# A change to a kernel

A Trainium2 kernel in raw Bass. Each change is traced through the code before it is run; then its result is given, and at the end why.

## The inputs

From the reference program:

~~~python
D_MODEL = 1024
BATCH = 1
SEQ = 512
DEPTH = 2
MLA_HEADS = 4
MLA_Q_LORA = 384
MLA_KV_LORA = 256
MLA_NOPE_DIM = 128
MLA_ROPE_DIM = 64
MLA_V_DIM = 128
MLA_WIDTH = MLA_HEADS * MLA_V_DIM
ROPE_THETA = 10000.0
Q_BLOCK = 128
MLSTM_HEADS = 4
MLSTM_HEAD_DIM = 64
MLSTM_WIDTH = MLSTM_HEADS * MLSTM_HEAD_DIM
MLSTM_CONV = 5
MLSTM_CHUNK = 64
FNET_GROUPS = 4
FNET_GROUP_DIM = 64
FNET_WIDTH = FNET_GROUPS * FNET_GROUP_DIM
MIX_WIDTH = MLA_WIDTH + MLSTM_WIDTH + FNET_WIDTH
IN_SPLITS = (MLA_Q_LORA, MLA_KV_LORA, MLA_ROPE_DIM, MLSTM_WIDTH, MLSTM_WIDTH, MLSTM_WIDTH, 4 * MLSTM_HEADS, FNET_WIDTH)
D_IN = MLA_Q_LORA + MLA_KV_LORA + MLA_ROPE_DIM + 3 * MLSTM_WIDTH + 4 * MLSTM_HEADS + FNET_WIDTH
D_FF = 2816
PLE_DIM = 256
EPS = 1e-6
HEAD_DIM = 64
A_Q_HEADS = 8
A_KV_HEADS = 2
WINDOW = 128
ROPE_DIM = HEAD_DIM // 4
ROPE_THETA_2 = 500000.0
B_HEADS = 4
B_DK = 64
B_DV = 64
C_HEADS = 4
C_DK = 64
C_DV = 64
CONV_WIDTH = 4
CHUNK = 64
C_CONV_CH = C_HEADS * (2 * C_DK + C_DV)
def setup_inputs(seed=0):
    out = dict(first_inputs(seed))
    for name, value in second_inputs(seed + 1).items():
        if name != "x":
            out[name + "_2"] = value
    return out
def setup_inputs(seed=0):
    import zlib
    import numpy as np
    out = dict(_drawn_inputs(seed))
    spreads = {}
    factors = {'ffn1_norm': 4.462,
     'mix_norm': 2.796,
     'mla_q_norm': 8.0,
     'mla_kv_norm': 8.0,
     'mlstm_conv_b': 2.794,
     'mlstm_i_bias': 8.0,
     'mlstm_head_norm': 8.0,
     'mlstm_skip': 8.0,
     'fnet_b': 3.896,
     'ffn2_norm': 5.568,
     'ple_gate_norm': 8.0,
     'ple_post_norm': 4.555,
     'norm_mix_2': 2.685,
     'attn_q_norm_2': 8.0,
     'attn_k_norm_2': 8.0,
     'attn_sinks_2': 200.0,
     'hgrn_out_norm_2': 7.925,
     'gdn_a_log_2': 3.366,
     'gdn_out_norm_2': 7.901,
     'norm_ffn_2': 5.479}
    for name, (base, spread) in spreads.items():
        noise = np.random.default_rng([zlib.crc32(name.encode()), seed]).standard_normal(out[name].shape)
        drawn = base * np.exp(spread * noise) if base else spread * noise
        out[name] = __import__('jax').numpy.asarray(drawn.astype(out[name].dtype))
    for name, factor in factors.items():
        out[name] = (out[name] * factor).astype(out[name].dtype)
    return out
~~~

## The kernel

This version passes the check below. Parts that the changes do not touch are left out, as marked.

~~~python
import math
from contextlib import ExitStack
import numpy as np
import concourse.bass as bass
from concourse import mybir
F32 = mybir.dt.float32
F32R = mybir.dt.float32r
I32 = mybir.dt.int32
ALU = mybir.AluOpType
ACT = mybir.ActivationFunctionType
AX = mybir.AxisListType
P = 128
S = 512
ST = S // P
D = 1024
# ... lines 16 to 19 left out
HD = 64
H = 4
# ... lines 22 to 104 left out
        dst, base = (second, common) if name in BLOCK2 else (first, 0)
# ... lines 106 to 123 left out
def program(nc, t, where, ctx):
    def sb(name, shape, dt=F32):
        return ctx.enter_context(nc.sbuf_tensor(name, shape, dt))
# ... lines 127 to 131 left out
    R = sb("stream_rstd", [P, S])
# ... lines 133 to 146 left out
    ps = [ctx.enter_context(nc.psum_tensor(f"ps{i}", [P, S], F32)) for i in range(8)]
    V, A, T, G = nc.vector, nc.scalar, nc.tensor, nc.gpsimd
    RAW, HL, CW = 3, 4, DT * P
# ... lines 150 to 154 left out
    HD_AT, X_AT = 0, SPLIT
    HL_AT = X_AT + SPLIT
    SPARE_AT = HL_AT + 2 * HL * CW
    REST_AT = SPARE_AT + SPARE
# ... lines 159 to 213 left out
        def done(self, ins):
            self.tick(ins)
            self.eng.wait_ge(self.sem, self.count)
# ... lines 217 to 231 left out
    def C(name, rows=None, a=0, b=None):
        at, width, r = where[name]
        return cst[0:(rows or r), at + a:at + (width if b is None else b)]
# ... lines 235 to 240 left out
    def col(l, table, name, k=0, rows=P):
        at, width = table[name]
        src = parg if table is cg else par1[:, l, :] if table is c1 else par2[:, l, :]
# ... lines 244 to 250 left out
    def split_products(bank, lhs_hi, lhs_lo, rhs_hi, rhs_lo, kt, before=None, first=True, last=True):
        for k in range(kt):
            if before:
                before(k)
            T.matmul(bank, lhs_hi(k), rhs_hi(k), start=(first and k == 0), stop=False)
            T.matmul(bank, lhs_hi(k), rhs_lo(k), start=False, stop=False)
            mm = T.matmul(bank, lhs_lo(k), rhs_hi(k), start=False, stop=(last and k == kt - 1))
        return mm
# ... lines 259 to 272 left out
        for _ in range(count):
# ... lines 274 to 278 left out
    class Ring:
        def __init__(self, items):
# ... lines 281 to 283 left out
            self.landed = [ctx.enter_context(nc.semaphore(f"w_landed{b}")) for b in range(RAW)]
# ... lines 285 to 299 left out
        def load(self, sp, n):
            if n >= len(self.items):
                return
            src, size = self.items[n]
# ... lines 304 to 487 left out
        def __init__(self, st, name, src, dst, gains, width, space, bank, lhs=None):
# ... lines 489 to 660 left out
                st.sem(f"a{l}{half}_{n}") for n in ("landed", "scaled", "added", "used", "folded", "summed")]
# ... lines 662 to 702 left out
    class Embed:
# ... lines 704 to 721 left out
        def act(self, act, n):
            for j in range(DT):
# ... lines 724 to 728 left out
                act.wait_ge(self.copied, j + 1)
# ... lines 730 to 732 left out
        def act_root(self, act):
            act.wait_ge(self.sums, 1)
            A.activation(e_rstd, ps[7][:, :], ACT.Sqrt, scale=1.0 / D, bias=C("eps")).then_inc(self.rooted, 1)
# ... lines 736 to 750 left out
    class FeedForward:
# ... lines 752 to 774 left out
        def pe(self, pe):
            n = self.n0
            for c, (t0, nt) in enumerate(CHUNKS):
                for j in range(t0, t0 + nt):
# ... lines 779 to 782 left out
                    for a in range(2 if j else 0):
# ... lines 784 to 786 left out
                        split_products(ps[2 * (j % 2) + a][:, :], ring.tile(ring.hi, n), ring.tile(ring.lo, n),
# ... lines 788 to 794 left out
                for o in range(DT):
# ... lines 796 to 800 left out
                    split_products(ps[4 + o % 2][:, :], ring.tile(ring.hi, n), ring.tile(ring.lo, n),
# ... lines 802 to 841 left out
        def dve(self, dve):
            n = self.n0
            for c, (t0, nt) in enumerate(CHUNKS):
                for j in range(t0, t0 + nt):
# ... lines 846 to 849 left out
                    V.tensor_tensor(gn[:, j % 2, :], ps[2 * (j % 2)][:, :], R[:, :], ALU.mult).then_inc(self.gate_read, 1)
# ... lines 851 to 858 left out
                    V.tensor_tensor(self.hid.lo[:, j - t0, :], hf[:, j % 2, :], self.hid.hi[:, j - t0, :].bitcast(F32),
                                    ALU.subtract).then_inc(self.hid_ready, 1)
# ... lines 861 to 910 left out
    class LateMlstm(LateHeads):
# ... lines 912 to 920 left out
        def dve_output(self, dve, low):
# ... lines 922 to 927 left out
            for p in range(2):
                dve.wait_ge(self.gate_ready, p + 1)
                dve.wait_ge(self.skipped, p + 1)
                V.tensor_tensor(yv[:, 4 + p, :], self.src[:, p, :], self.mo[:, p, :], ALU.mult).then_inc(self.ready, 1)
            for p in range(2):
                low(dve, 6 + p)
    class LateDelta(LateHeads):
# ... lines 935 to 942 left out
        def dve_output(self, dve, low):
            for c in range(4):
                self.norms.dve_scale(dve, c, (0, 1, 6, 7)[c])
                dve.wait_ge(self.norms.ready, c + 1)
                V.tensor_tensor(yv[:, 4 + c, :], self.norms.x[c], self.gates[c], ALU.mult).then_inc(self.ready, 1)
# ... lines 948 to 950 left out
    class ProjectOut:
        AHEAD = 4
        BANKS = (4, 5, 2, 3, 4, 5, 4, 5)
        def __init__(self, st, emit, late, gates=None):
# ... lines 955 to 987 left out
        def act_high(self, act, i):
            A.activation(ys.hi[:, self.order[i], :], yv[:, self.order[i], :], ACT.Copy).then_inc(self.high, 1)
# ... lines 990 to 1011 left out
        def dve_low(self, dve, i):
            k = self.order[i]
            dve.wait_ge(self.high, i + 1)
            V.tensor_tensor(ys.lo[:, k, :], yv[:, k, :], ys.hi[:, k, :].bitcast(F32), ALU.subtract).then_inc(self.low, 1)
# ... lines 1016 to 1034 left out
    class GateEmbed:
        BANKS = (0, 1, 4, 5, 4, 5, 4, 5)
# ... lines 1037 to 1044 left out
        def pe(self, pe):
# ... lines 1046 to 1048 left out
            for j in range(2, DT):
# ... lines 1050 to 1053 left out
                split_products(ps[self.BANKS[j]][:, :], ring.tile(ring.hi, n), ring.tile(ring.lo, n),
# ... lines 1055 to 1072 left out
        def dve(self, dve):
            for j in range(DT):
# ... lines 1075 to 1078 left out
                V.tensor_tensor(gn[:, j % 2, :], ps[self.BANKS[j]][:, :], R[:, :], ALU.mult).then_inc(self.read, 1)
# ... lines 1080 to 1089 left out
    class FinalShift(ShiftEmit):
# ... lines 1091 to 1104 left out
        def act(self, act, k):
            if k == 0:
                act.wait_ge(self.weights, 2)
            A.activation(sq[:, k % 2, :], h[:, k, :], ACT.Square, scale=final_w[:, k:k + 1]).then_inc(self.squares, 1)
# ... lines 1109 to 1113 left out
    class FinalNorm:
# ... lines 1115 to 1117 left out
        def act(self, act, j):
# ... lines 1119 to 1125 left out
            if j == 9:
                act.wait_ge(self.summed, 1)
                A.activation(rope_tmp, ps[5][:, :], ACT.Sqrt, scale=1.0 / D, bias=C("eps")).then_inc(self.rooted, 1)
# ... lines 1129 to 1162 left out
    class Project:
        def __init__(self, st, x, source, count, width):
# ... lines 1165 to 1167 left out
            self.copied, self.row_sums, self.row_rooted, self.rows_inverted = [
                st.sem("in_" + n) for n in ("copied", "row_sums", "row_rooted", "rows_inverted")]
            self.spread = st.sem("in_spread")
        def pe(self, pe):
            paired_products(pe, self.x, self.n0, (ps[0][:, :], ps[1][:, :]), self.source.tile_wait(pe))
            self.norm.pe(pe)
            for j in range(2, self.count):
                n = self.n0 + j
                ring.ready(pe, n)
                if j >= 4:
                    pe.wait_ge(self.copied, j - 3)
                split_products(ps[j % 4][:, :], ring.tile(ring.hi, n), ring.tile(ring.lo, n),
                               lambda k: self.x.hi[:, k, :], lambda k: self.x.lo[:, k, :], DT).then_inc(ring.used, 1)
                if j == 2:
                    pe.wait_ge(self.copied, 1)
# ... lines 1183 to 1221 left out
    class Project1(Project):
# ... lines 1223 to 1236 left out
        def sp(self, sp):
            y, cq, ckv, kr, mx, mo, gi, gf, vz, uq, ukv = self.m
            for i in range(self.count + 4):
                ring.load(sp, self.n0 + i + RAW)
            sp.wait_ge(self.copied, 1)
# ... lines 1242 to 1258 left out
        def act(self, act):
            y, cq, ckv, kr, mx, mo, gi, gf, vz, uq, ukv = self.m
            for j in range(self.count + 4):
# ... lines 1262 to 1266 left out
                if j == 4:
                    act.wait_ge(self.copied, 3)
                    self.nq.square(act)
                if j == 6:
                    act.wait_ge(self.copied, 5)
# ... lines 1272 to 1283 left out
        def dve(self, dve):
            y, cq, ckv, kr, mx, mo, gi, gf, vz, uq, ukv = self.m
            dst = [cq[:, 0, :], cq[:, 1, :], cq[:, 2, :], ckv[:, 0, :], ckv[:, 1, :], mx[:, 0, 2:2 + S], mx[:, 1, 2:2 + S],
                   mo[:, 0, :], mo[:, 1, :], kr_tmp]
            for j in range(self.count):
# ... lines 1289 to 1298 left out
                V.tensor_tensor(dst[j], ps[j % 4][:, :], R[:, :], ALU.mult).then_inc(self.spread if j == 9 else self.copied, 1)
# ... lines 1300 to 1317 left out
    def mixer1_buffers():
# ... lines 1319 to 1321 left out
        gi, gf = m.get(S), m.get(S)
# ... lines 1323 to 1331 left out
        return (yv, cq, ckv, kr, mx, mo, gi, gf, vz, uq, ukv), (part, spec, second, dft, fw, thr, m_rows)
# ... lines 1333 to 1340 left out
    def mlstm_buffers(sp_):
        low = work_space()[0]
        conv, xc = low.get(2, S), low.get(2, S)
        qk = low.get(2, 2, S)
        ws = sp_.get(2, 2, P)
        absf, soft, lf, F, a, M = [sp_.get(S) for _ in range(6)]
        rows_a, rows_m, rows_t = sp_.get(S), sp_.get(S), sp_.get(S)
        acol = sp_.get(ST, 36)
        return conv, xc, qk, ws, absf, soft, lf, F, a, M, rows_a, rows_m, rows_t, acol
# ... lines 1350 to 1352 left out
    def mixer1(l, m, work, spectrum):
        part, spec, second, dft, fw, thr, m_rows = spectrum
        y, cq, ckv, kr, mx, mo, gi, gf, vz, uq, ukv = m
        sp_ = work.copy()
        conv, xc, qk, ws, absf, soft, lf, F, a, M, rows_a, rows_m, rows_t, acol = mlstm_buffers(sp_)
        cqn, ckvn = cq, ckv
        first_zone = Space(sp_.at, 10 * S)
        qn, qr = sp_.get(H, S), sp_.get(2, S)
        kn_at = sp_.at
        kn = sp_.get(H, S)
        second_zone = Space(sp_.at, 11 * S)
        vn = sp_.get(ST, S)
# ... lines 1365 to 1373 left out
        ukv_hi = aliased(f"ukv_hi{l}", [P, 2, 2 * S], split_at + 6 * S)
        ckv_hi = aliased(f"ckv_hi{l}", [P, 2, S], HD_AT)
        uq_lo = aliased(f"uq_lo{l}", [P, 3, 768], uq_at)
        cq_lo = aliased(f"cq_lo{l}", [P, 3, S], kn_at)
        ukv_lo = aliased(f"ukv_lo{l}", [P, 2, 2 * S], ukv_at)
        ckv_lo = aliased(f"ckv_lo{l}", [P, 2, S], REST_AT + 3 * S)
        top, nmax, total, inv = sp_.get(16), sp_.get(16), sp_.get(16), sp_.get(16)
# ... lines 1381 to 1387 stand in the diff
        qks = [first_zone.get(2, ST, S), second_zone.get(2, ST, S)]
        dens, nums = [first_zone.get(S), second[:, 0, :]], [first_zone.get(S), second[:, 1, :]]
        hsum = conv
        m_of = [soft, lf, F, a, M] + [m_rows[:, i, :] for i in range(3)]
# ... lines 1392 to 1400 left out
        last_pieces = [(slice(3 * P, S), 29), (slice(2 * P, 3 * P), 30), (slice(P, 2 * P), 31), (slice(0, P), 32)]
# ... lines 1402 to 1404 left out
        MID = S // 2
        def head(a_, p, e, cols):
            return qk[64 * e:64 * e + 64, a_, p, cols]
        def span(g, j):
            return slice(j * P, S) if groups[g][1] == 0 else slice(0, (j + 1) * P)
        def own_span(g, j):
            return slice(j * P, (j + 1) * P) if g >= 4 else span(g, j)
        def others(g, j):
            return slice(0, 0) if g < 4 else slice((j + 1) * P, S) if groups[g][1] == 0 else slice(0, j * P)
        with Stage() as st:
            done, copied = st.sem("done"), st.sem("copied")
# ... lines 1416 to 1419 left out
            landed, conv_ready, xc_ready, zeroed = st.sem("landed"), st.sem("conv_ready"), st.sem("xc_ready"), st.sem("zeroed")
            gate_in, gate_out, rows_ready, cols_done = (st.sem("gate_in"), st.sem("gate_out"), st.sem("rows_ready"),
                                                        st.sem("cols_done"))
# ... lines 1423 to 1433 left out
            def _(sp):
                sp.dma_start(ws.rearrange("p a b m -> p (a b m)"), t["mqk"][l, :, :]).then_inc(landed, 16)
                sp.wait_ge(rows_ready, 3)
                sp.dma_start(t["rows"][0, :, :], rows_m[0:36, :]).then_inc(rows_stored, 16)
                sp.dma_start(t["rows"][1, :, :], rows_t[0:36, :]).then_inc(rows_stored, 16)
                sp.wait_ge(rows_stored, 32)
                for g, dst in enumerate((soft, lf, F, a, M)):
                    r = mlstm_row(g)
                    sp.dma_start(dst, t["rows"][0, r:r + 1, :].partition_broadcast(P)).then_inc(m_spread, 16)
                sp.wait_ge(copied, 14)
# ... lines 1444 to 1453 left out
            def fourier(pe, f):
                if f < 8:
                    j, k = divmod(f, 4)
                elif f < 16:
# ... lines 1458 to 1461 left out
                bank = ps[4 if j % 2 else 7]
# ... lines 1463 to 1468 left out
                if j < 2:
                    mm = T.matmul(bank[:, :], vz[:, k, 384 + c * P:384 + (c + 1) * P], dft[:, k, :], start=(k == 0), stop=(k == 3))
                elif j < 4:
                    src = part[:, c, MID + 1:S] if k % 2 else part[:, c, 1:MID] if k else part[:, c, 0:MID + 1]
                    dst = bank[:, MID + 1:S] if k >= 2 else bank[:, 1:MID] if k else bank[:, 0:MID + 1]
                    lhs = C("dft_c") if k % 2 == 0 else C("dft_n") if k == 3 else C("dft_s")
                    mm = T.matmul(dst, lhs, src, start=(k % 2 == 0), stop=(k % 2 == 1))
                else:
                    mm = T.matmul(bank[:, :], fw[:, c, :], spec[:, c, :], start=True, stop=True)
                if f in (3, 7, 11, 15, 16, 17):
                    mm.then_inc(dft_done, 1)
            def fourier_copy(act, j):
                act.wait_ge(dft_done, j + 1)
                bank, c = ps[4 if j % 2 else 7], j % 2
                if j < 2:
                    ins = A.activation(part[:, c, :], bank[:, :], ACT.Copy)
                elif j < 4:
                    A.activation(spec[:, c, 0:MID + 1], bank[:, 0:MID + 1], ACT.Copy)
                    ins = A.activation(spec[:, c, MID + 1:S], bank[:, S - 1:MID:-1], ACT.Copy)
                else:
                    ins = A.activation(y[:, 6 + c, :], bank[:, :], ACT.Identity, bias=col(l, c1, "fnet_b", c))
                ins.then_inc(dft_copied, 1)
            def scores(pe, m):
# ... lines 1492 to 1494 left out
                elif m < 4:
                    pe.wait_ge(exp_ready, 2 * NP)
                else:
                    pe.wait_ge(qk_copied, m - 3 if m < 6 else m - 1)
                T.matmul(score_bank(m)[:, :], head(1, p, hh, slice(jj * P, (jj + 1) * P)), head(0, p, hh, slice(0, S)),
                         start=True, stop=True).then_inc(qk_done, 1)
# ... lines 1501 to 1506 stand in the diff
                    if i >= 4:
                        pe.wait_ge(copied, i - 3)
                    bank = ps[i % 4][:, :]
                    if i == 2:
                        pe.wait_ge(uq_low, 1)
                        pe.wait_ge(cq_low, 3)
# ... lines 1513 to 1553 stand in the diff
                            hd = 2 * (n // ST) + f
# ... lines 1555 to 1560 stand in the diff
                    if n >= 2:
# ... lines 1562 to 1567 stand in the diff
                            hd = 2 * (u // ST) + f
                            mm = products(ps[4 + f][:, q], lambda k: vn[:, k, hd * P:(hd + 1) * P], lambda k: pT[:, u % 2, f, k, :], ST)
                        mm.then_inc(y_ready, 1)
                    if n == NP:
                        scores(pe, 2)
                        scores(pe, 3)
                    if 1 <= n <= NP:
                        for f in range(2):
                            g = 2 * (n - 1) + f
# ... lines 1577 to 1582 stand in the diff
                    if n == NP:
                        scores(pe, 4)
                        scores(pe, 5)
                for s_, (g, j) in enumerate(steps):
                    p, d, e = groups[g]
# ... lines 1588 to 1596 left out
                    if k == 0:
                        if q == 1:
                            pe.wait_ge(y_copied, 4)
                        elif q == 2:
                            pe.wait_ge(qk_copied, 16)
                        elif q == 3:
# ... lines 1603 to 1606 left out
                    if g == len(groups) - 1:
                        if k == 0:
                            pe.wait_ge(evacuated, 2 * q)
                        upto = slice(j * P, (j + 1) * P)
                        for i in range(ST - 1, j - 1, -1):
                            mm = T.matmul(ps[last_banks[j]][:, upto], vz[:, i, at:at + P], wgt[:, ST - 1 - i, upto],
                                          start=(i == ST - 1), stop=(i == j))
                    else:
# ... lines 1615 to 1620 stand in the diff
                own, rest = own_span(g, j), others(g, j)
                ins = A.activation(wgt[:, s_ % 4, own], wgt[:, s_ % 4, own], ACT.Exp)
                if rest.start < rest.stop:
                    rc = mlstm_row(g)
                    ins = A.activation(wgt[:, s_ % 4, rest], m_of[g][:, rest], ACT.Exp, bias=acol[:, j, rc:rc + 1])
                ins.then_inc(decay_ready, 1)
            def evacuate(act, q, e):
# ... lines 1628 to 1630 left out
                top, bottom = slice(0, HD), slice(HD, P)
                dst, of = (top, (top, bottom)) if e == 0 else (bottom, (bottom, top))
                A.activation(nums[q % 2][dst, :], sums(q, e)[of[0], :], ACT.Copy)
                A.activation(dens[q % 2][dst, :], sums(q, e)[of[1], :], ACT.Abs).then_inc(evacuated, 1)
            def evacuate_last(act, i):
                q = NQ - 1
                cols, count = last_pieces[i]
                act.wait_ge(used, count)
                bank = ps[(0, 1, 6, 3)[i]]
                A.activation(nums[q % 2][HD:P, cols], bank[HD:P, cols], ACT.Copy)
                A.activation(dens[q % 2][HD:P, cols], bank[0:HD, cols], ACT.Abs).then_inc(evacuated, 1)
            @st.block.scalar
            def _(act):
                A.activation(uq_hi[:, :, :], uq[:, :, 0:S], ACT.Copy).then_inc(uq_high, 1)
                for k in range(3):
                    A.activation(cq_hi[:, k, :], cq[:, k, :], ACT.Copy).then_inc(cq_high, 1)
                for k in range(2):
                    A.activation(ckv_hi[:, k, :], ckv[:, k, :], ACT.Copy).then_inc(ckv_high, 1)
                for k in range(2):
                    A.activation(ukv_hi[:, k, :], ukv[:, k, :], ACT.Copy).then_inc(ukv_high, 1)
                for i, j in enumerate(ORDER):
                    if i == 2:
                        act.wait_ge(gate_in, 1)
# ... lines 1654 to 1677 stand in the diff
                            A.activation(y[:, f, :], ps[4 + f][:, :], ACT.Copy).then_inc(y_copied, 1)
                    for f in range(2):
                        g, u = 2 * n + f, unit(n, f)
                        act.wait_ge(negmax_ready, g + 1)
                        if n >= 2:
# ... lines 1683 to 1688 stand in the diff
                    decay(act, s_)
                act.wait_ge(y_ready, NP)
                for f in range(2):
                    A.activation(y[:, 2 + f, :], ps[4 + f][:, :], ACT.Copy).then_inc(y_copied, 1)
                for s_, (g, j) in enumerate(steps):
# ... lines 1694 to 1709 left out
            def bound(dve, order, q):
                dve.wait_ge(evacuated, 2 * q + 2)
                dve.wait_ge(t_spread, 128)
                V.tensor_tensor(dens[q % 2], dens[q % 2], thr[:, q, :], ALU.max).then_inc(bounded, 1)
# ... lines 1714 to 1719 stand in the diff
                if s_ == 0:
                    dve.wait_ge(m_spread, 128)
                    dve.wait_ge(copied, 19)
                if s_ >= 4:
                    dve.wait_ge(used, s_ - 3)
                rc = mlstm_row(g)
                V.tensor_scalar(wgt[:, s_ % 4, r], m_of[g][:, r], acol[:, j, rc:rc + 1], 0.0, ALU.add, ALU.min) \
                 .then_inc(arg_ready, 1)
            @st.block.vector
            def _(dve):
                order = Order(dve, st.sem("dve_order"))
                R = slice(0, 36)
                dve.wait_ge(uq_high, 1)
                V.tensor_tensor(uq_lo[:, :, 0:S], uq[:, :, 0:S], uq_hi[:, :, :].bitcast(F32), ALU.subtract).then_inc(uq_low, 1)
                for k in range(3):
                    dve.wait_ge(cq_high, k + 1)
                    V.tensor_tensor(cq_lo[:, k, :], cq[:, k, :], cq_hi[:, k, :].bitcast(F32), ALU.subtract).then_inc(cq_low, 1)
                V.scalar_tensor_tensor(out=absf[R, :], in0=gf[R, :], scalar=-1.0, in1=gf[R, :], op0=ALU.mult, op1=ALU.max).then_inc(gate_in, 1)
                for k in range(2):
                    dve.wait_ge(ckv_high, k + 1)
                    V.tensor_tensor(ckv_lo[:, k, :], ckv[:, k, :], ckv_hi[:, k, :].bitcast(F32), ALU.subtract).then_inc(ckv_low, 1)
                for k in range(2):
                    dve.wait_ge(ukv_high, k + 1)
                    V.tensor_tensor(ukv_lo[:, k, :], ukv[:, k, :], ukv_hi[:, k, :].bitcast(F32), ALU.subtract).then_inc(ukv_low, 1)
# ... lines 1744 to 1749 left out
                        if k < 4:
                            order.done(ins)
                    ins.then_inc(conv_ready, 1)
                for r in range(3):
# ... lines 1754 to 1774 stand in the diff
                            g = 2 * (n - 2) + f
                            dve.wait_ge(pT_ready, g + 1)
                            V.tensor_copy(pT[:, n % 2, f, :, :],
                                          ps[2 + f][:, :].rearrange("p (k q) -> p k q", k=ST)).then_inc(pT_copied, 1)
# ... lines 1779 to 1784 left out
                    if n < NP:
                        for f in range(2):
                            g, u = 2 * n + f, unit(n, f)
                            dve.wait_ge(scores_ready, g + 1)
# ... lines 1789 to 1794 stand in the diff
                for s_ in range(len(steps) + 1):
                    if EARLY <= s_ < len(steps):
                        argument(dve, s_)
                    if s_ >= 1:
# ... lines 1799 to 1805 left out
                    q, i = divmod(s_, 2 * ST)
                    if 1 <= q < NQ and i == 2:
                        bound(dve, order, q - 1)
                    if 1 <= q < NQ and 3 <= i <= 6:
                        invert(dve, q - 1, slice((i - 3) * PIECE, (i - 2) * PIECE))
                q = NQ - 1
                for i, (cols, _) in enumerate(last_pieces):
                    den, num = dens[q % 2][:, cols], nums[q % 2][:, cols]
                    dve.wait_ge(evacuated, 2 * q + 2 + i)
                    V.tensor_tensor(den, den, thr[:, q, cols], ALU.max).then_inc(bounded, 1)
# ... lines 1816 to 1820 left out
                    V.tensor_tensor(hsum[:, 1, cols], hsum[:, 1, cols], num, ALU.add)
            @st.block.gpsimd
            def _(pool):
                order = Order(pool, st.sem("pool_order"))
                for s_, (g, j) in enumerate(steps):
# ... lines 1826 to 1829 left out
                    q, i = divmod(s_, 2 * ST)
                    if q and i == 2 * ST - 1:
                        q -= 1
                        p, d = divmod(q, 2)
# ... lines 1834 to 1840 left out
        return hsum, xc, mo
    def mixer2_buffers():
# ... lines 1843 to 1849 left out
        vn = m.get(ST, 384)
        return aq, ak, bq, bf, bg, cx, cgt, cb, ca, vn, m
    aq, ak, bq, bf, bg, cx, cgt, cb, ca, vn, slack = mixer2_buffers()
# ... lines 1853 to 1869 left out
    class HeadNorms:
# ... lines 1871 to 1906 left out
        def dve_invert(self, dve, cols=slice(0, S)):
            dve.wait_ge(self.rooted, self.norms_before + 1)
            V.reciprocal(self.rstd[self.rows, cols], self.root[self.rows, cols]).then_inc(self.inverted, 1)
        def pe_spread(self, pe, r, bank, pieces=1):
# ... lines 1911 to 1918 left out
    class Project2(Project):
        def __init__(self, st, l, x, source, late, final=None):
# ... lines 1921 to 1928 left out
            self.g_in, self.g_out, self.rows_ready = st.sem("g_in"), st.sem("g_out"), st.sem("rows_ready")
            self.cols_done, self.cols_ready, self.eg_done, self.eg_ready = [
                st.sem(s) for s in ("cols_done", "cols_ready", "eg_done", "eg_ready")]
# ... lines 1932 to 1941 left out
        def pool(self, pool):
            order = Order(pool, self.conv_order)
            for c in range(4, 6):
                w_ = lambda k: col(self.l, c2, "conv_w", 4 * c + k)
                pool.wait_ge(self.copied, c + 1)
# ... lines 1947 to 1954 left out
        def pe_after(self, pe, j):
# ... lines 1956 to 1959 left out
            if j == 10:
                pe.wait_ge(self.rows_ready, 1)
# ... lines 1962 to 1964 left out
                mm.then_inc(self.cols_done, 1)
# ... lines 1966 to 1994 left out
        def act_after(self, act, j):
# ... lines 1996 to 2001 left out
            if j == 7:
                act.wait_ge(self.copied, 7)
                A.activation(rowc[R4, :], rowc[R4, :], ACT.Sigmoid).then_inc(self.g_out, 1)
                A.activation(nega[R4, 0:1], col(l, c2, "a_log", 0, 4), ACT.Exp).then_inc(self.g_out, 1)
                A.activation(rowg[R4, :], rowg[R4, :], ACT.Identity, bias=col(l, c2, "dt_bias", 0, 4)).then_inc(self.g_out, 1)
            if j == 8:
                act.wait_ge(self.g_in, 1)
                A.activation(head_root[R4, :], head_root[R4, :], ACT.Exp, scale=-1.0).then_inc(self.g_out, 1)
# ... lines 2010 to 2014 left out
            if j == 10:
                act.wait_ge(self.rows_ready, 1)
                self.l2.act_root(act)
                act.wait_ge(self.cols_done, 1)
                A.activation(dcols.rearrange("p j c -> p (j c)"), ps[7][:, 0:ST * 68], ACT.Copy).then_inc(self.cols_ready, 1)
                act.wait_ge(self.cols_ready, 1)
                A.activation(ecol[:, :, 0:4], dcols[:, :, 32:36], ACT.Exp).then_inc(self.cols_ready, 1)
                A.activation(ecol[:, :, 4:8], dcols[:, :, 64:68], ACT.Exp).then_inc(self.cols_ready, 1)
                act.wait_ge(self.conv, 6)
                for c in range(2):
                    act.wait_ge(self.eg_done, c + 1)
                    A.activation(eGB[:, c, :], ps[4 + c][:, :], ACT.Exp).then_inc(self.eg_ready, 1)
            if j == 12:
                act.wait_ge(self.copied, 12)
# ... lines 2029 to 2034 left out
            if j == 14:
                act.wait_ge(self.f_in, 1)
                A.activation(flat(taps), flat(taps), ACT.Exp, scale=-1.0).then_inc(self.f_out, 1)
                act.wait_ge(self.f_out, 1)
                A.activation(flat(taps), flat(taps), ACT.Ln, bias=C("one")).then_inc(self.f_out, 1)
            if j == 20:
                act.wait_ge(self.f_in, 2)
                A.activation(flat(taps), flat(taps), ACT.Exp).then_inc(self.f_out, 1)
                act.wait_ge(self.f_out, 3)
                A.activation(flat(taps), flat(taps), ACT.Ln, bias=C("one")).then_inc(self.f_out, 1)
                A.activation(flat(bf), flat(bf), ACT.Sigmoid, scale=-1.0).then_inc(self.f_out, 1)
        def dve_after(self, dve, j):
# ... lines 2047 to 2053 left out
            if j < 4:
                w_ = lambda k: col(self.l, c2, "conv_w", 4 * j + k)
                dve.wait_ge(self.copied, j + 1)
# ... lines 2057 to 2065 left out
            if j == 9:
# ... lines 2067 to 2073 left out
                V.tensor_tensor(chunks(rowc[64:68, :]), gv[:, :, P - 1:P].to_broadcast([4, ST, P]), gv, ALU.subtract) \
                 .then_inc(self.rows_ready, 1)
# ... lines 2076 to 2082 left out
            if j == 13:
# ... lines 2084 to 2086 left out
                dve.wait_ge(self.copied, 14)
# ... lines 2088 to 2130 left out
        def dve(self, dve):
            for j in range(self.count):
# ... lines 2133 to 2139 left out
                if j != 6:
                    V.tensor_tensor(self.dst[j], ps[j % 4][:, :], R[:, :], ALU.mult).then_inc(self.copied, 1)
                else:
                    V.tensor_tensor(cb[0:4, :], ps[j % 4][0:4, :], R[0:4, :], ALU.mult)
                    V.tensor_tensor(ca[0:4, :], ps[j % 4][32:36, :], R[32:36, :], ALU.mult).then_inc(self.copied, 1)
# ... lines 2145 to 2158 left out
    def mixer2(l):
# ... lines 2160 to 2201 left out
        with Stage() as st:
# ... lines 2203 to 2223 left out
            zeroed, ws_done, v_ready, s_done, s_ready = (st.sem("zeroed"), st.sem("ws_done"), st.sem("v_ready"), st.sem("s_done"),
# ... lines 2225 to 2276 left out
            def window_act(act):
                for m in range(11):
                    g = m - 2
                    def copy(half):
                        act.wait_ge(pT_ready, 2 * g + half + 1)
                        A.activation(pT[g % 2][half], ps[2][:, :], ACT.Copy).then_inc(pT_copied, 1)
# ... lines 2283 to 2295 left out
                    if m == 8:
                        act.wait_ge(negmax_ready, 9)
                        A.activation(w_esink, w_esink, ACT.Exp).then_inc(exp_ready, 1)
                    if m >= 3:
                        n = m - 3
                        j, p = units[n]
                        cols = slice(2 * p * P, (2 * p + 2) * P)
                        act.wait_ge(y_ready, n + 1)
                        A.activation(yv[:, j, cols], ps[3][:, cols], ACT.Copy).then_inc(y_copied, 1)
                    if 0 <= g < 8:
                        copy(1)
                    if m == 10:
                        act.wait_ge(inv_turned, 1)
                        A.activation(inv_rows, ps[2][0:8, :], ACT.Copy).then_inc(inv_rows_ready, 1)
                    yield
            def window_dve(dve):
# ... lines 2312 to 2314 left out
                for m in range(11):
                    if m < 8:
                        j, p = units[m]
                        heads, cols = slice(2 * j, 2 * j + 2), slice(2 * p, 2 * p + 2)
# ... lines 2319 to 2354 left out
            def hgrn_pe(pe):
# ... lines 2356 to 2366 left out
                for g in range(len(steps)):
# ... lines 2368 to 2376 left out
                    L = LEVELS[steps[g][0]]
# ... lines 2378 to 2427 left out
            def hgrn_act(act):
                for i in range(len(steps)):
                    act.wait_ge(diff_ready, 2 * i + 2)
                    A.activation(E[:, i % 2, :], E[:, i % 2, :], ACT.Exp).then_inc(decay_ready, 1)
                    yield
                act.wait_ge(tail_in, 2)
                A.activation(flat(kd), flat(kd), ACT.Exp).then_inc(tail_exp, 1)
                A.activation(flat(qd), flat(cum), ACT.Exp).then_inc(tail_exp, 1)
                A.activation(et, cum.rearrange("p c (j k) -> p c j k", k=P)[:, :, :, P - 1], ACT.Exp).then_inc(tail_exp, 1)
                for _ in range(3):
                    yield
                for c in range(2):
                    for e in range(2):
# ... lines 2441 to 2443 left out
                        A.activation(off[:, hd, 0:512], ps[2 * e][:, :], ACT.Copy).then_inc(off_copied, 1)
                        A.activation(off[:, hd, 512:768], ps[2 * e + 1][:, 0:256], ACT.Copy).then_inc(off_copied, 1)
# ... lines 2446 to 2460 left out
            def hgrn_dve(dve):
# ... lines 2462 to 2465 left out
                for i in range(len(steps) + 3):
# ... lines 2467 to 2481 left out
                    if i < len(steps):
                        v, c = steps[i]
                        L = LEVELS[v]
# ... lines 2485 to 2491 left out
                    if 1 <= i <= len(steps):
                        g = i - 1
                        v, c = steps[g]
                        L = LEVELS[v]
# ... lines 2496 to 2510 left out
                    if i >= 3:
                        g = i - 3
                        v, c = steps[g]
                        L = LEVELS[v]
# ... lines 2515 to 2904 left out
        order = Order(V, st.sem("modulation_order"))
# ... lines 2906 to 2980 left out
def tiles(w, cols=None):
    L, K, N = w.shape
# ... lines 2983 to 2986 left out
    L, n, _, K = a.shape
    return np.ascontiguousarray(a.reshape(L, n // 2, 2, P, K).transpose(0, 1, 3, 2, 4).reshape(L, n // 2, P, 2 * K))
def rows(w):
    L, K, N = w.shape
# ... lines 2991 to 3004 left out
def lay_out(x):
    L = DEPTH
# ... lines 3007 to 3040 left out
    order = [0, 4, 1, 5, 2, 6, 3, 7]
    aq = aq.reshape(L, D, 8, HD)[:, :, order].reshape(L, D, 512)
    gates = np.zeros((L, D, P), np.float32)
# ... lines 3044 to 3080 left out
~~~

## The check

Each version is built for the chip and then run in the instruction-level simulator with its race detector on. The run must end, and the outputs must be finite and agree with the reference within bounds. A version can fail by a data race, a semaphore race, a deadlock, NaN or inf, wrong values, a read of memory that it has not written, or a refusal by the build. The simulator fills memory that was never written with NaN and refuses most reads of bytes that still belong to an earlier tile.

## Change 1, to the kernel above

~~~diff
--- before.py
+++ after.py
@@ -1381,7 +1381,7 @@
         NP = H * ST // 2
         score = [[ps[b][:, :] for b in banks] for banks in ((0, 1), (6, 7))]
         probs = [prob[:, 0, :], prob[:, 1, :], prob[:, 2, :], mx[:, 0, 0:S]]
-        ORDER = (4, 5, 0, 1, 2, 3) + tuple(range(6, 14))
+        ORDER = (4, 5, 0, 1, 2, 3, 6, 7, 8, 9)
         unit = lambda n, f: (2 * (n // ST) + f) * ST + n % ST
         turned_src = [qr[:, 0, :], qr[:, 1, :], kr]
         halves_of = [slice(0, HD), slice(HD, P)]
@@ -1501,6 +1501,24 @@
             def scores_copy(act, m):
                 act.wait_ge(qk_done, m + 1)
                 A.activation(qks[m // 8][:, m % 2, m // 2 % ST, :], score_bank(m)[:, :], ACT.Copy).then_inc(qk_copied, 1)
+            def values(pe):
+                for j in range(ST):
+                    cols = slice(j * P, (j + 1) * P)
+                    split_products(ps[2 + j][:, :], lambda k: ckv_hi[:, k, cols], lambda k: ckv_lo[:, k, cols],
+                                   lambda k: ukv_hi[:, k, 512:1024], lambda k: ukv_lo[:, k, 512:1024], 2).then_inc(done, 1)
+            def queries_keys(pe):
+                pe.wait_ge(landed, 16)
+                for j in range(4):
+                    a_, p = divmod(j, 2)
+                    pe.wait_ge(xc_ready, p + 1)
+                    pe.wait_ge(copied, 11 + j)
+                    T.matmul(ps[2 + j][:, :], ws[:, a_, p, :], xc[:, p, :], start=True, stop=True).then_inc(done, 1)
+            def columns_of_rows(pe):
+                pe.wait_ge(rows_ready, 1)
+                for j in range(ST):
+                    mm = T.transpose(ps[5][:, 2 * P + 36 * j:2 * P + 36 * j + 36], rows_a[0:36, j * P:(j + 1) * P],
+                                     C("ident")[0:36, 0:36])
+                mm.then_inc(cols_done, 1)
             @st.block.tensor
             def _(pe):
                 for i, j in enumerate(ORDER):
@@ -1513,41 +1531,26 @@
                     if j == 6:
                         pe.wait_ge(ukv_low, 2)
                         pe.wait_ge(ckv_low, 2)
-                    cols = slice(j % 6 * P, (j % 6 + 1) * P) if j < 10 else slice((j - 10) * P, (j - 9) * P)
+                    cols = slice(j % 6 * P, (j % 6 + 1) * P)
                     if 4 <= j < 6:
                         mm = products(bank, lambda k: uq[:, k, j * P:(j + 1) * P], lambda k: cqn[:, k, :], 3)
                     elif j < 4:
                         mm = split_products(bank, lambda k: uq_hi[:, k, cols], lambda k: uq_lo[:, k, cols],
                                             lambda k: cq_hi[:, k, :], lambda k: cq_lo[:, k, :], 3)
-                    elif j < 10:
+                    else:
                         mm = split_products(bank, lambda k: ukv_hi[:, k, cols], lambda k: ukv_lo[:, k, cols],
                                             lambda k: ckv_hi[:, k, :], lambda k: ckv_lo[:, k, :], 2)
-                    else:
-                        mm = split_products(bank, lambda k: ckv_hi[:, k, cols], lambda k: ckv_lo[:, k, cols],
-                                            lambda k: ukv_hi[:, k, 512:1024], lambda k: ukv_lo[:, k, 512:1024], 2)
                     mm.then_inc(done, 1)
                     if i == 3:
                         pe.wait_ge(copied, 2)
                         for r in range(3):
                             T.matmul(ps[4 + r][:, :], C("rot_mla"), turned_src[r], start=True, stop=True).then_inc(turned, 1)
-                pe.wait_ge(copied, 14)
-                pe.wait_ge(landed, 16)
-                for j in range(4):
-                    a_, p = divmod(j, 2)
-                    pe.wait_ge(xc_ready, p + 1)
-                    T.matmul(ps[(14 + j) % 4][:, :], ws[:, a_, p, :], xc[:, p, :], start=True, stop=True).then_inc(done, 1)
-                pe.wait_ge(rows_ready, 1)
-                for j in range(ST):
-                    mm = T.transpose(ps[7][:, 36 * j:36 * j + 36], rows_a[0:36, j * P:(j + 1) * P], C("ident")[0:36, 0:36])
-                mm.then_inc(cols_done, 1)
                 pe.wait_ge(rotated, 3)
-                pe.wait_ge(copied, 18)
+                pe.wait_ge(copied, 10)
                 for n in range(NP + 2):
                     if n < NP:
                         i = n % ST
                         q = slice(i * P, (i + 1) * P)
-                        if n == 1:
-                            pe.wait_ge(copied, 19)
                         if n >= 2:
                             pe.wait_ge(exp_ready, 2 * n - 2)
                         for f in range(2):
@@ -1555,6 +1558,12 @@
                             T.matmul(score[n % 2][f], qn[:, hd, q], kn[:, hd, :], start=True, stop=False)
                         for f, half in enumerate(halves_of):
                             T.matmul(score[n % 2][f], qr[half, n // ST, q], kr[half, :], start=False, stop=True).then_inc(scores_ready, 1)
+                    if n == 0:
+                        values(pe)
+                    if n == 1:
+                        queries_keys(pe)
+                    if n == 3:
+                        columns_of_rows(pe)
                     if n == NP:
                         scores(pe, 0)
                         scores(pe, 1)
@@ -1562,6 +1571,10 @@
                         u = n - 2
                         q = slice(u % ST * P, (u % ST + 1) * P)
                         pe.wait_ge(pT_copied, 2 * u + 2)
+                        if u == 0:
+                            pe.wait_ge(copied, 18)
+                        if u == 2:
+                            pe.wait_ge(copied, 19)
                         if u == ST:
                             pe.wait_ge(y_copied, 2)
                         for f in range(2):
@@ -1577,6 +1590,8 @@
                             pe.wait_ge(probs_ready, g + 1)
                             if g >= 2:
                                 pe.wait_ge(pT_copied, g - 1)
+                            else:
+                                pe.wait_ge(copied, 15 + g)
                             for k in range(ST):
                                 mm = T.transpose(ps[2 + f][:, k * P:(k + 1) * P], probs[g % 4][:, k * P:(k + 1) * P], C("ident"))
                             mm.then_inc(pT_ready, 1)
@@ -1615,6 +1630,9 @@
                         mm = T.matmul(sums(q, e)[:, r], vz[:, j, at:at + P], wgt[:, s_ % 4, r], start=(k == 0), stop=(k == ST - 1))
                     mm.then_inc(used, 1)
                 idle_products(ps[2][:, :], 6)
+            def queries_keys_copy(act, j):
+                act.wait_ge(done, 15 + j)
+                A.activation(qk[:, j // 2, j % 2, :], ps[2 + j][:, :], ACT.Copy, scale=HD ** -0.5 if j < 2 else 1.0).then_inc(copied, 1)
             def decay(act, s_):
                 g, j = steps[s_]
                 act.wait_ge(arg_ready, s_ + 1)
@@ -1654,24 +1672,20 @@
                         A.activation(soft[0:36, :], absf[0:36, :], ACT.Exp, scale=-1.0).then_inc(gate_out, 1)
                         act.wait_ge(gate_out, 1)
                         A.activation(soft[0:36, :], soft[0:36, :], ACT.Ln, bias=C("one", 36)).then_inc(gate_out, 1)
-                    if i == 10:
-                        act.wait_ge(gate_in, 2)
-                        A.activation(M[0:36, :], M[0:36, :], ACT.Exp, scale=-1.0).then_inc(gate_out, 1)
                     if i == 5:
                         for c in range(2):
                             act.wait_ge(conv_ready, c + 1)
                             A.activation(xc[:, c, :], conv[:, c, :], ACT.Silu, bias=col(l, c1, "conv_b", c)).then_inc(xc_ready, 1)
                     act.wait_ge(done, i + 1)
-                    dst = (qn[:, j, :] if j < 4 else qr[:, j - 4, :] if j < 6 else kn[:, j - 6, :] if j < 10
-                           else vn[:, j - 10, :])
+                    dst = qn[:, j, :] if j < 4 else qr[:, j - 4, :] if j < 6 else kn[:, j - 6, :]
                     A.activation(dst, ps[i % 4][:, :], ACT.Copy).then_inc(copied, 1)
-                for j in range(4):
-                    act.wait_ge(done, 15 + j)
-                    A.activation(qk[:, j // 2, j % 2, :], ps[(14 + j) % 4][:, :], ACT.Copy, scale=HD ** -0.5 if j < 2 else 1.0) \
-                     .then_inc(copied, 1)
-                act.wait_ge(cols_done, 1)
-                A.activation(acol.rearrange("p j c -> p (j c)"), ps[7][:, 0:144], ACT.Copy).then_inc(copied, 1)
                 for n in range(NP):
+                    if n == 1:
+                        for j in range(2):
+                            queries_keys_copy(act, j)
+                    if n == 4:
+                        act.wait_ge(cols_done, 1)
+                        A.activation(acol.rearrange("p j c -> p (j c)"), ps[5][:, 2 * P:2 * P + 144], ACT.Copy).then_inc(copied, 1)
                     if n == ST + 1:
                         act.wait_ge(y_ready, ST)
                         for f in range(2):
@@ -1683,6 +1697,16 @@
                             act.wait_ge(pT_ready, g - 3)
                         A.activation(probs[g % 4], score[n % 2][f], ACT.Exp, scale=MLA_SCALE,
                                      bias=nmax[:, u:u + 1], accum_out=total[:, u:u + 1]).then_inc(exp_ready, 1)
+                    if n == 0:
+                        for j in range(ST):
+                            act.wait_ge(done, 11 + j)
+                            A.activation(vn[:, j, :], ps[2 + j][:, :], ACT.Copy).then_inc(copied, 1)
+                    if n == 1:
+                        for j in range(2, 4):
+                            queries_keys_copy(act, j)
+                    if n == 3:
+                        act.wait_ge(gate_in, 2)
+                        A.activation(M[0:36, :], M[0:36, :], ACT.Exp, scale=-1.0).then_inc(gate_out, 1)
                 for s_ in range(EARLY):
                     scores_copy(act, 2 * s_)
                     scores_copy(act, 2 * s_ + 1)
@@ -1714,6 +1738,26 @@
                 dve.wait_ge(bounded, q + 1)
             def invert(dve, q, cols):
                 V.reciprocal(dens[q % 2][:, cols], dens[q % 2][:, cols]).then_inc(inverted, 1)
+            def gates(dve, order):
+                R = slice(0, 36)
+                dve.wait_ge(gate_out, 2)
+                order.done(V.scalar_tensor_tensor(out=lf[R, :], in0=gf[R, :], scalar=0.0, in1=soft[R, :], op0=ALU.min, op1=ALU.subtract))
+                order.done(V.memset(absf[R, :], 1.0))
+                order.done(V.tensor_tensor_scan(F[R, :], absf[R, :], lf[R, :], 0.0, ALU.mult, ALU.add))
+                yield
+                order.done(V.tensor_tensor(a[R, :], gi[R, :], F[R, :], ALU.subtract))
+                order.done(V.tensor_tensor_scan(lf[R, :], absf[R, :], a[R, :], 0.0, ALU.mult, ALU.max))
+                V.tensor_tensor(M[R, :], F[R, :], lf[R, :], ALU.add).then_inc(gate_in, 1)
+                yield
+                dve.wait_ge(gate_in, 2)
+                order.done(V.tensor_scalar(F[R, :], lf[R, :], -1.0, None, ALU.mult))
+                for m, (dst, src) in enumerate(((rows_a, a), (rows_m, F), (rows_t, M))):
+                    if m == 2:
+                        dve.wait_ge(gate_out, 3)
+                    V.tensor_copy(dst[0:32, :], src[0:32, :]).then_inc(zeroed, 1)
+                    dve.wait_ge(zeroed, m + 1)
+                    V.tensor_copy(dst[32:36, :], src[32:36, ::-1]).then_inc(rows_ready, 1)
+                    yield
             def argument(dve, s_):
                 g, j = steps[s_]
                 r = own_span(g, j)
@@ -1754,21 +1798,7 @@
                     dve.wait_ge(turned, r + 1)
                     rotate(dve, order, turned_src[r], ps[4 + r][:, :], rope_mla, tmp).then_inc(rotated, 1)
                     dve.wait_ge(rotated, r + 1)
-                dve.wait_ge(gate_out, 2)
-                order.done(V.scalar_tensor_tensor(out=lf[R, :], in0=gf[R, :], scalar=0.0, in1=soft[R, :], op0=ALU.min, op1=ALU.subtract))
-                order.done(V.memset(absf[R, :], 1.0))
-                order.done(V.tensor_tensor_scan(F[R, :], absf[R, :], lf[R, :], 0.0, ALU.mult, ALU.add))
-                order.done(V.tensor_tensor(a[R, :], gi[R, :], F[R, :], ALU.subtract))
-                order.done(V.tensor_tensor_scan(lf[R, :], absf[R, :], a[R, :], 0.0, ALU.mult, ALU.max))
-                V.tensor_tensor(M[R, :], F[R, :], lf[R, :], ALU.add).then_inc(gate_in, 1)
-                dve.wait_ge(gate_in, 2)
-                order.done(V.tensor_scalar(F[R, :], lf[R, :], -1.0, None, ALU.mult))
-                for m, (dst, src) in enumerate(((rows_a, a), (rows_m, F), (rows_t, M))):
-                    if m == 2:
-                        dve.wait_ge(gate_out, 3)
-                    V.tensor_copy(dst[0:32, :], src[0:32, :]).then_inc(zeroed, 1)
-                    dve.wait_ge(zeroed, m + 1)
-                    V.tensor_copy(dst[32:36, :], src[32:36, ::-1]).then_inc(rows_ready, 1)
+                gate = gates(dve, order)
                 for n in range(NP + 2):
                     if n >= 2:
                         for f in range(2):
@@ -1789,6 +1819,8 @@
                             order.done(V.reduce_max(top[:, u:u + 1], score[n % 2][f], AX.X))
                             V.tensor_scalar(nmax[:, u:u + 1], top[:, u:u + 1], -MLA_SCALE, None, ALU.mult) \
                              .then_inc(negmax_ready, 1)
+                    if n < 5:
+                        next(gate)
                     if NP - 1 <= n <= NP:
                         for s_ in range(2 * (n - NP + 1), 2 * (n - NP + 2)):
                             argument(dve, s_)
~~~

### Trace

1. Hunks in order.
- `ORDER` drops 10..13: ten projections, `done` and `copied` 1..10.
- New PE helpers: `values` (ps2..5, `done` 11..14), `queries_keys` (ps2..5, `done` 15..18, waits `copied` 11+j), `columns_of_rows` (ps[5] columns 256..400, `cols_done`).
- PE prologue loses those blocks; `copied` 18 becomes 10; the `copied` 19 wait at n==1 goes.
- The helpers are called at n=0, 1, 3.
- Value products wait `copied` 18 (u==0) and 19 (u==2).
- Transposes for g<2 wait `copied` 15+g.
- ACT: `queries_keys_copy`; vn copies after n=0; qk copies split around n=1; M Exp after n=3; acol copy before n=4.
- DVE: gate chain becomes generator `gates`, advanced for n<5.

2. Counts. NP = 4*4//2 = 8. ACT increments `copied` 1..10 (projections), 11..14 (vn), 15,16 (qk j=0,1), 17,18 (j=2,3), 19 (acol). Total 19 and order match the old numbering, so `sp.wait_ge(copied, 14)` and `dve.wait_ge(copied, 19)` keep their meaning. `gates` yields 1+1+3 = 5 times against five `next(gate)` calls; the fifth stops at the last yield, so no StopIteration.

3. `values` at n=0: are ps2..5 free? ps2 and ps3 last held projections i=6,7, read by copies 7 and 8; `pe.wait_ge(copied, 10)` covers them. ps4, ps5 held the rotation products, read by `rotate`; `pe.wait_ge(rotated, 3)` covers them. Scores n=0 write ps0, ps1 (i=8,9, copies 9,10), n=1 write ps6, ps7; ps6 is under `rotated` 3. The operands were awaited at j==6. Closed.

4. `queries_keys` at n=1: ps[2+j] is overwritten after `copied` 11+j, the vn copy of that bank. `xc_ready` and `landed` are awaited. ACT reads after `done` 15+j. Each bank has writer and reader paired.

5. Transposes at n=1: g=0 into ps2 waits `copied` 15, g=1 into ps3 waits 16; both copies sit at the head of ACT n=1 and need only `done` 15,16, issued earlier on PE. Products at u=0 write ps4, ps5 after `copied` 18, which covers qk reads of both banks and vn. No cycle: copies 17,18 follow the n=1 exps, which need DVE n=1 maxima.

6. `columns_of_rows` at n=3: region of ps5. u=0 writes columns 0..128, u=1 128..256, the transposes 256..400, u=2 256..384 after `copied` 19, u=3 384..512 later still. Columns 256..400 were last read by qk copy 18, awaited at n=2. Each `products` group opens and closes by itself, assuming its start flag; the helper is left out. The Trainium skill, PSUM — Partial Sum Buffer, states that a first matmul clears bits, not data, so u=0 results survive. Data ranges do not overlap.

7. Bank sharing on ps5: can ACT's acol read overlap a PE write? PE order at n=3 is scores, `columns_of_rows` (increments `cols_done`), then u=1 products into `ps[4 + f][:, q]`, q=128..256. ACT reads `ps[5][:, 2*P:2*P+144]` at the head of n=4, after `cols_done` 1. The same skill page states that two engines on one bank and quadrant collide even at disjoint columns, and the acol read spans all 128 partitions, as does the product. So some order is needed between u=1, f=1 and the acol copy.

8. Does PE wait for the copy? The printed waits before u=1 are `pT_copied` 4; `copied` 19 is awaited only at u==2. `pT_copied` 4 comes from DVE n=3 copies, which need `pT_ready` 4 from PE n=2. Nothing of ACT n=4 lies behind it. So the product is not ordered after the copy.

9. Does the copy wait for the product? ACT before it: n=3 exps wait `negmax_ready` 7,8 and `pT_ready` g-3 = 3,4 (PE n=2 transposes). `negmax_ready` 8 follows `scores_ready` 8, from PE n=3 scores, which precede the products. The M Exp waits `gate_in` 2, from DVE n=1. DVE before its n=3 maxima: pT copies waiting `pT_ready` 3,4, and lines 1779 to 1784, left out; by the PE wait `probs_ready` g+1 at 1<=n, they scale probs of pair n-1, which depends on exps. Whether a hidden DVE wait holds pT reuse on `y_ready` cannot be read; the slot n%2=1 at n=3 has no earlier product reader, and a wait on u=1 before its own pT copy would be a cycle. `cols_done` fires before the products issue. No printed chain orders u=1's write before the read.

10. Timing of the overlap. After `cols_done`, PE proceeds to u=1 as soon as `pT_copied` 4 holds; f=0 writes ps4, f=1 writes ps5, four matmuls each. ACT must finish two exps of n=3, each after DVE maxima on n=3 scores, then the M Exp. DVE does the pT copies first in n=3, so the products probably run earlier than the copy, but no semaphore says so. A detector working on ordering sees an unordered TensorE write and ScalarE read in bank 5. In the old code the transposes went to ps7 and `copied` 19 was awaited at n==1 before scores wrote ps7, which closed exactly this pairing; the new wait stands one unit late for the bank, though right for the bytes.

11. Deadlock check on the gate chain. DVE n=0 chunk waits `gate_out` 2 (ACT i==2, early). n=1 chunk increments `gate_in` 2. n=2 chunk gives `rows_ready` 1, needed by PE n=3; DVE n=2 needs scores n=2 and `pT_ready` 1,2, all earlier on PE. n=3 chunk gives rows_m. n=4 chunk waits `gate_out` 3, from ACT after n=3 exps, which need nothing of DVE later than n=3. DVE n=4 maxima need PE scores n=4, waiting `exp_ready` 6. ACT n=4 needs `cols_done`, from PE n=3. PE n=4 needs `copied` 19, independent of PE n=4. The chain resolves.

12. SBUF lifetimes. `soft, lf, F, a, M` are overwritten by SP broadcasts after `rows_ready` 3 and the stores, unchanged. M: DVE write, `gate_in` 2, ACT Exp, `gate_out` 3, copy. The gate chain now reads `gf`, `gi`, later than before; whether `prob`, `pT` or `tmp` alias those or `rows_*` is in left-out lines. `probs[3]` is `mx[:, 0, 0:S]`, written at g=3, after conv completed (`conv_ready` on ACT). `ckv_lo`, `ukv_*` are read by `values` after n=0 scores; exp g=0 may write `prob[:, 0]` concurrently, and the placement of `prob` is left out, so an alias there cannot be decided. `cq_lo` over kn is as before. vn is written after the n=0 exps and read after `copied` 18.

13. Weighing. Counts, cycles and byte ranges close. The open item on printed lines is bank 5: the u=1, f=1 product and the acol copy have no ordering semaphore, a bank conflict across all quadrants. It depends on the detector treating PSUM by bank rather than by bytes; the check lists bank conflicts among data races. A hidden alias with `prob` would also show as a data race. The forecast is a data race.

Verdict before the run: it fails with a data race (chance of passing: 30 in 100).

### Result

The version failed with a data race.

~~~text
PsumBankConflict: PSUM bank conflict (core 0): Activation READ(ps5) and the earlier PE WRITE(ps5) both use PSUM bank 5, partitions 0-31, and nothing orders them: the earlier instruction is PE instruction #2081 and engine Activation is only synchronized with PE instructions through #2073.
Prior Instruction I-3937 :  PE Matmult out=[dt.float32@ps5_set+128:[[512, 128], [1, 128]]] in=[dt.float32@arena_49_set+24080:[[39560, 128], [1, 128]], dt.float32@arena_49_set+20240:[[39560, 128], [1, 128]]] start_tensor_calc=False stop_tensor_calc=True tile_size=(128, 128) tile_position=(0, 0)  update:S[y_ready_2]++1
Current Instruction I-4302 : ACT Activation wait:S[cols_done_2]>=1 out=[dt.float32@arena_49_set+13312:[[39560, 128], [1, 144]]] in=[dt.float32@ps5_set+256:[[512, 128], [1, 144]], 0, 1, 0] func=ActivationFunctionType.Copy  update:S[copied_2]++1
~~~

## Trying a fix

Steps 7 to 10 found it: PE #2081 is the u=1, f=1 product on `ps5`, updating `y_ready`; I-4302 is the `acol` copy, synchronized only through #2073. PE must await `copied` 19 before u=1 instead of u=2, mirroring the u=0 wait and preceding any further write to bank 5.

~~~diff
--- before.py
+++ after.py
@@ -1574,5 +1574,5 @@
                         if u == 0:
                             pe.wait_ge(copied, 18)
-                        if u == 2:
+                        if u == 1:
                             pe.wait_ge(copied, 19)
                         if u == ST:
~~~

The transposes precede the wait on PE, and the u=1 products follow it, so the copy has bank 5 alone. The risk is a cycle: copy 19 needs the exps of n=3, whose scores, earlier transposes and `pT_copied` sources all precede u=1. `gate_in` 2 comes from DVE n=1. No printed wait leads back to u=1. A later alias of the gate buffers in left-out lines remains possible, but the counts are unchanged, so a pass is likely. Chance of passing: 86 in 100.

The patched version passed the check.

The run confirms that `copied` 19, awaited at `if u == 1:`, orders the pair and closes no cycle; it was not run on a chip. The patch cures the fault. It holds the `ps4` product and the n=3 transposes behind the `acol` copy too. The cause says "PE must await `copied` 19 before u=1", but a wait for `y_ready` 2 on ACT before the copy, not run, would serve as well.

## Why change 1 failed

The rule comes from the Trainium skill, PSUM — Partial Sum Buffer: two engines may not use one bank and quadrant unordered, whatever the columns. In the original kernel the transposes used ps[7], and `copied` 19 at n==1 held back the next write there. By that page a chip would raise `PSUM_COLLISION` and could read wrong `acol` values if the two overlapped (not run).

The trace in hindsight. Steps 7 to 9 decided it: they named the pair in the message and found no ordering chain either way. One statement in step 13 is false: the printed check does not list bank conflicts among data races; only the result shows that this one is classed so. Step 6's closing claim that data ranges do not overlap holds only for u=0 and u=1: u=2 writes into columns 256..384 and u=3 into 384..512, both over part of 256..400, and `copied` 19 keeps them apart from the copy. Step 13's doubt over bank versus byte tracking is settled, since the message reports a conflict at disjoint columns. Step 9's doubt over a hidden DVE wait is settled too: no such order reaches ACT. Steps 6, 9 and 12 rested on left-out lines (`products`, the DVE probs block, the placement of `prob`), and step 10's timing was a guess. The alias doubt of step 12 did not show: the patched version keeps `values` at n=0 and the simulator accepts it.

To carry over. When a PE result is parked in spare columns of a PSUM bank that a running loop also writes, list every PE write to that bank between the producer's increment and the wait on the reader's copy. Each such write that shares a quadrant with the copy must be ordered against it, whatever its columns: the writer waits for the copy, or, where the write leaves the parked columns alone, the reader waits for the write.
